# Scheduling hints: a new set of named order edges around the second layer's attention, with the early output-projection products moved to other slots

A Trainium2 kernel in Tile, reviewed for correctness before it was run.

## The reference

~~~python
import math
import jax, jax.numpy as jnp
from jax import lax
import numpy as np
D_MODEL = 1024
BATCH = 1
SEQ = 1024
DEPTH = 2
CHUNK = 64
Q_BLOCK = 128
N_MIXERS = 2
N_A = (DEPTH + 1) // 2
N_B = DEPTH // 2
MLA_HEADS = 8
MLA_NOPE = 128
MLA_ROPE = 64
MLA_V = 128
MLA_Q_RANK = 384
MLA_KV_RANK = 256
MLA_IN = MLA_Q_RANK + MLA_KV_RANK + MLA_ROPE
ROPE_THETA = 10000.0
DIFF_HEADS = 8
DIFF_HEAD_DIM = 64
DIFF_V = 2 * DIFF_HEAD_DIM
DIFF_IN = 3 * DIFF_HEADS * 2 * DIFF_HEAD_DIM
D_FF = -(-8 * D_MODEL // (3 * 256)) * 256
ALPHA = (2 * DEPTH) ** 0.25
BETA = (8 * DEPTH) ** -0.25
LN_EPS = 1e-5
RMS_EPS = 1e-6
NEG_BIG = -1e30
kernel_name = "hybrid_mla_diffattn_deepnorm_encoder"
def _layernorm(x, g, b):
    x32 = x.astype(jnp.float32)
    mu = jnp.mean(x32, axis=-1, keepdims=True)
    var = jnp.mean(jnp.square(x32 - mu), axis=-1, keepdims=True)
    y = (x32 - mu) * lax.rsqrt(var + LN_EPS) * g.astype(jnp.float32) + b.astype(jnp.float32)
    return y.astype(x.dtype)
def _rmsnorm(x, g):
    x32 = x.astype(jnp.float32)
    y = x32 * lax.rsqrt(jnp.mean(jnp.square(x32), axis=-1, keepdims=True) + RMS_EPS)
    return (y * g.astype(jnp.float32)).astype(x.dtype)
def _chunk_mask(q_start, seq):
    q_idx = q_start + jnp.arange(Q_BLOCK)
    k_idx = jnp.arange(seq)
    return (k_idx[None, :] // CHUNK) <= (q_idx[:, None] // CHUNK)
def _rope_tables(seq, dtype):
    inv_freq = ROPE_THETA ** (-jnp.arange(0, MLA_ROPE, 2, dtype=jnp.float32) / MLA_ROPE)
    ang = jnp.arange(seq, dtype=jnp.float32)[:, None] * inv_freq[None, :]
    return jnp.cos(ang).astype(dtype), jnp.sin(ang).astype(dtype)
def _apply_rope(x, cos, sin):
    x1, x2 = jnp.split(x, 2, axis=-1)
    return jnp.concatenate([x1 * cos - x2 * sin, x1 * sin + x2 * cos], axis=-1)
def _to_blocks(t, n_blocks):
    b = t.shape[0]
    t = t.reshape((b, n_blocks, Q_BLOCK) + t.shape[2:])
    return jnp.moveaxis(t, 1, 0)
def _from_blocks(t):
    t = jnp.moveaxis(t, 0, 1)
    return t.reshape((t.shape[0], t.shape[1] * t.shape[2]) + t.shape[3:])
def _mla_mixer(x, w_in, g_q, g_kv, w_uq, w_ukv, w_o):
    b, s, _ = x.shape
    h = x @ w_in
    c_q, c_kv, k_rope = jnp.split(h, [MLA_Q_RANK, MLA_Q_RANK + MLA_KV_RANK], axis=-1)
    c_q = _rmsnorm(c_q, g_q)
    c_kv = _rmsnorm(c_kv, g_kv)
    q = (c_q @ w_uq).reshape(b, s, MLA_HEADS, MLA_NOPE + MLA_ROPE)
    q_nope, q_rope = q[..., :MLA_NOPE], q[..., MLA_NOPE:]
    kv = (c_kv @ w_ukv).reshape(b, s, MLA_HEADS, MLA_NOPE + MLA_V)
    k_nope, v = kv[..., :MLA_NOPE], kv[..., MLA_NOPE:]
    cos, sin = _rope_tables(s, x.dtype)
    q_rope = _apply_rope(q_rope, cos[:, None, :], sin[:, None, :])
    k_rope = _apply_rope(k_rope, cos, sin)
    scale = (MLA_NOPE + MLA_ROPE) ** -0.5
    n_blocks = s // Q_BLOCK
    def block(args):
        i, qn_b, qr_b = args
        logits = (jnp.einsum('bqhd,bkhd->bhqk', qn_b, k_nope, preferred_element_type=jnp.float32)
                  + jnp.einsum('bqhd,bkd->bhqk', qr_b, k_rope, preferred_element_type=jnp.float32))
        logits = jnp.where(_chunk_mask(i * Q_BLOCK, s), logits * scale, NEG_BIG)
        p = jax.nn.softmax(logits, axis=-1)
        o = jnp.einsum('bhqk,bkhd->bqhd', p.astype(v.dtype), v, preferred_element_type=jnp.float32)
        return o.astype(x.dtype)
    o = lax.map(block, (jnp.arange(n_blocks), _to_blocks(q_nope, n_blocks), _to_blocks(q_rope, n_blocks)))
    o = _from_blocks(o).reshape(b, s, MLA_HEADS * MLA_V)
    return o @ w_o
def _diff_mixer(x, w_in, lam_q1, lam_k1, lam_q2, lam_k2, g_sub, w_o, lambda_init):
    b, s, _ = x.shape
    qk_w = DIFF_HEADS * 2 * DIFF_HEAD_DIM
    h = x @ w_in
    q, k, v = jnp.split(h, [qk_w, 2 * qk_w], axis=-1)
    q = q.reshape(b, s, DIFF_HEADS, 2, DIFF_HEAD_DIM)
    k = k.reshape(b, s, DIFF_HEADS, 2, DIFF_HEAD_DIM)
    v = v.reshape(b, s, DIFF_HEADS, DIFF_V)
    f32 = jnp.float32
    lam = (jnp.exp(jnp.sum(lam_q1.astype(f32) * lam_k1.astype(f32)))
           - jnp.exp(jnp.sum(lam_q2.astype(f32) * lam_k2.astype(f32))) + lambda_init)
    slopes = jnp.exp2(-8.0 * jnp.arange(1, DIFF_HEADS + 1, dtype=f32) / DIFF_HEADS)
    scale = DIFF_HEAD_DIM ** -0.5
    n_blocks = s // Q_BLOCK
    k_pos = jnp.arange(s)
    def block(args):
        i, q_b = args
        q_pos = i * Q_BLOCK + jnp.arange(Q_BLOCK)
        dist = jnp.abs(q_pos[:, None] - k_pos[None, :]).astype(f32)
        logits = jnp.einsum('bqhmd,bkhmd->bmhqk', q_b, k, preferred_element_type=f32) * scale
        logits = logits - slopes[:, None, None] * dist
        logits = jnp.where(_chunk_mask(i * Q_BLOCK, s), logits, NEG_BIG)
        p = jax.nn.softmax(logits, axis=-1)
        a = p[:, 0] - lam * p[:, 1]
        o = jnp.einsum('bhqk,bkhe->bqhe', a.astype(v.dtype), v, preferred_element_type=f32)
        return o.astype(x.dtype)
    o = lax.map(block, (jnp.arange(n_blocks), _to_blocks(q, n_blocks)))
    o = _from_blocks(o)
    o = _rmsnorm(o, g_sub) * (1.0 - lambda_init)
    return o.reshape(b, s, DIFF_HEADS * DIFF_V) @ w_o
def _swiglu(x, w_gu, w_down):
    gate, up = jnp.split(x @ w_gu, 2, axis=-1)
    return (jax.nn.silu(gate) * up) @ w_down
def setup_inputs(seed: int = 0) -> dict:
    key = jax.random.key(seed)
    ks = jax.random.split(key, 24)
    n = jax.random.normal
    f = jnp.float32
    d = D_MODEL
    return {
        "x": n(ks[0], (BATCH, SEQ, d), f),
        "mla_w_in": n(ks[1], (N_A, d, MLA_IN), f) * d ** -0.5,
        "mla_g_q": 1.0 + 0.02 * n(ks[2], (N_A, MLA_Q_RANK), f),
        "mla_g_kv": 1.0 + 0.02 * n(ks[3], (N_A, MLA_KV_RANK), f),
        "mla_w_uq": n(ks[4], (N_A, MLA_Q_RANK, MLA_HEADS * (MLA_NOPE + MLA_ROPE)), f) * MLA_Q_RANK ** -0.5,
        "mla_w_ukv": n(ks[5], (N_A, MLA_KV_RANK, MLA_HEADS * (MLA_NOPE + MLA_V)), f) * MLA_KV_RANK ** -0.5,
        "mla_w_o": n(ks[6], (N_A, MLA_HEADS * MLA_V, d), f) * (MLA_HEADS * MLA_V) ** -0.5 * BETA,
        "diff_w_in": n(ks[7], (N_B, d, DIFF_IN), f) * d ** -0.5,
        "diff_lam_q1": 0.1 * n(ks[8], (N_B, DIFF_HEAD_DIM), f),
        "diff_lam_k1": 0.1 * n(ks[9], (N_B, DIFF_HEAD_DIM), f),
        "diff_lam_q2": 0.1 * n(ks[10], (N_B, DIFF_HEAD_DIM), f),
        "diff_lam_k2": 0.1 * n(ks[11], (N_B, DIFF_HEAD_DIM), f),
        "diff_g_sub": 1.0 + 0.02 * n(ks[12], (N_B, DIFF_V), f),
        "diff_w_o": n(ks[13], (N_B, DIFF_HEADS * DIFF_V, d), f) * (DIFF_HEADS * DIFF_V) ** -0.5 * BETA,
        "ln_mix_g": 1.0 + 0.02 * n(ks[14], (DEPTH, d), f),
        "ln_mix_b": 0.02 * n(ks[15], (DEPTH, d), f),
        "ffn_w_gu": n(ks[16], (DEPTH, d, 2 * D_FF), f) * d ** -0.5,
        "ffn_w_down": n(ks[17], (DEPTH, D_FF, d), f) * D_FF ** -0.5 * BETA,
        "ln_ffn_g": 1.0 + 0.02 * n(ks[18], (DEPTH, d), f),
        "ln_ffn_b": 0.02 * n(ks[19], (DEPTH, d), f),
    }
def reference(x, mla_w_in, mla_g_q, mla_g_kv, mla_w_uq, mla_w_ukv, mla_w_o,
              diff_w_in, diff_lam_q1, diff_lam_k1, diff_lam_q2, diff_lam_k2, diff_g_sub, diff_w_o,
              ln_mix_g, ln_mix_b, ffn_w_gu, ffn_w_down, ln_ffn_g, ln_ffn_b):
    h = x
    for i in range(DEPTH):
        j = i // N_MIXERS
        if i % N_MIXERS == 0:
            mix = _mla_mixer(h, mla_w_in[j], mla_g_q[j], mla_g_kv[j], mla_w_uq[j], mla_w_ukv[j], mla_w_o[j])
        else:
            lambda_init = 0.8 - 0.6 * math.exp(-0.3 * i)
            mix = _diff_mixer(h, diff_w_in[j], diff_lam_q1[j], diff_lam_k1[j], diff_lam_q2[j], diff_lam_k2[j],
                              diff_g_sub[j], diff_w_o[j], lambda_init)
        h = _layernorm(ALPHA * h + mix, ln_mix_g[i], ln_mix_b[i])
        h = _layernorm(ALPHA * h + _swiglu(h, ffn_w_gu[i], ffn_w_down[i]), ln_ffn_g[i], ln_ffn_b[i])
    return h
_drawn_inputs = setup_inputs
def setup_inputs(seed=0):
    import zlib
    import numpy as np
    out = dict(_drawn_inputs(seed))
    spreads = {}
    factors = {'mla_g_q': 8.0, 'mla_g_kv': 8.0, 'diff_lam_k1': 8.0, 'diff_lam_q2': 8.0, 'diff_g_sub': 8.0}
    for name, (base, spread) in spreads.items():
        noise = np.random.default_rng([zlib.crc32(name.encode()), seed]).standard_normal(out[name].shape)
        drawn = base * np.exp(spread * noise) if base else spread * noise
        out[name] = __import__('jax').numpy.asarray(drawn.astype(out[name].dtype))
    for name, factor in factors.items():
        out[name] = (out[name] * factor).astype(out[name].dtype)
    return out
~~~

## The kernel before

This version passed the check below.

Parts that the change does not touch are left out, as marked.

~~~python
import itertools
import math
from contextlib import ExitStack
import concourse.bass as bass
import concourse.tile as tile
from concourse import mybir
from concourse._compat import with_exitstack
F32 = mybir.dt.float32
F32R = mybir.dt.float32r
AF = mybir.ActivationFunctionType
ALU = mybir.AluOpType
PSUM = bass.MemoryType.PSUM
DRAM = bass.MemoryType.DRAM
P = 128
S = 1024
D = 1024
NTB = S // P
KD = D // P
H = 8
RQ = 384
RKV = 256
NQ = RQ // P
NKV = RKV // P
ROPE = 64
DFF = 2816
NFF = DFF // P
ALPHA = 4.0 ** 0.25
LN_EPS = 1e-5
RMS_EPS = 1e-6
MLA_SCALE = float(192.0 ** -0.5)
LAMBDA_INIT = 0.8 - 0.6 * math.exp(-0.3)
BIGF = 3.0e38
PS_BUFS = (4, 2, 2)
PS_BUFS_A = (2, 3, 3)
PS_BUFS_B = (3, 2, 2, 1)
LAST_ORDER = (6, 7, 4, 5, 2, 3, 0, 1)
# ... lines 37 to 69 left out
):
    nc = tc.nc
    V, A, G, T = nc.vector, nc.scalar, nc.gpsimd, nc.tensor
    cp = ctx.enter_context(tc.tile_pool(name="cp", bufs=1))
    sp = ctx.enter_context(tc.tile_pool(name="sp", bufs=8))
    ident = cp.tile([P, P], F32, tag="ident", name="ident")
    ones = cp.tile([P, P], F32, tag="ones", name="ones")
    cst = cp.tile([P, 48], F32, tag="cst", name="cst")
    edge = ctx.enter_context(tc.tile_pool(name="edge", bufs=1, side="right"))
    late = edge.tile([P, 504], F32, tag="edge", name="edge")
    wp = ctx.enter_context(tc.tile_pool(name="wp", bufs=3))
    big = ctx.enter_context(tc.tile_pool(name="big", bufs=5))
    apart = ctx.enter_context(tc.tile_pool(name="apart", bufs=1))
    ps, ps_bufs, ps_stack = None, None, None
    def banks(name, bufs):
# ... lines 85 to 88 left out
        ps = ps_stack.enter_context(tc.tile_pool(name=name, bufs=1, space=PSUM, reuse_waits="tile"))
    banks("ps0", PS_BUFS_A)
    dr = ctx.enter_context(tc.tile_pool(name="dr", bufs=1, space=DRAM))
# ... lines 92 to 98 left out
    def big_tile(name, dt=F32R):
        return big.tile([P, 2, 1024], dt, tag="big", name=name)
    def ps_s(name):
        return ps.tile([P, 512], F32, tag="s", bufs=ps_bufs[0], name=name)
    def ps_m(name):
        return ps.tile([P, 512], F32, tag="m", bufs=ps_bufs[1], name=name)
    def ps_t(name):
        return ps.tile([P, 512], F32, tag="t", bufs=ps_bufs[2], name=name)
    def ps_o(name):
        return ps.tile([P, 512], F32, tag="o", bufs=ps_bufs[3], name=name) if len(ps_bufs) > 3 else ps_m(name)
    def spin(n, name):
        t = ps_s(name)
        for i in range(n):
            T.matmul(t[:, :P], ones, ones, start=True, stop=True)
    def small(name, n=1):
        return sp.tile([P, 2], F32, tag="small", name=name, bufs=22)[:, :n]
    newest = {}
    def load_w(src, cols, name, hi=None, lo=None, eng=None, raw=None, after=()):
        if raw is None:
            raw = wp.tile([P, 1024], F32, tag="wr", bufs=2, name=f"r_{name}")
        newest["weight load"] = nc.sync.dma_start(raw[:, :cols], src).ins
        if hi is None:
            hi = wp.tile([P, 1024], F32R, tag="wh", name=f"h_{name}")
            lo = wp.tile([P, 1024], F32R, tag="wl", name=f"l_{name}")
# ... lines 123 to 128 left out
    def load_pairs(src, name):
        raw = wp.tile([P, 1024], F32, tag="wr", bufs=2, name=f"r_{name}")
        nc.sync.dma_start(raw, src)
        rows = []
        for i, tag in enumerate(("wh", "wl")):
            t = wp.tile([P, 2, 2, 256], F32R, tag=tag, name=f"{tag[1]}_{name}")
# ... lines 135 to 139 left out
    def mm3(ps_out, pairs):
        n = len(pairs)
        for i, (lh, ll, rh, rl) in enumerate(pairs):
            T.matmul(ps_out, lh, rh, start=(i == 0), stop=False)
            T.matmul(ps_out, lh, rl, start=False, stop=False)
            T.matmul(ps_out, ll, rh, start=False, stop=(i == n - 1))
    def tr(ps_out, in_):
        return T.transpose(ps_out, in_, ident).ins
    def bcast_row(pool, src, n, name, tag, eng=None):
        t = pool.tile([P, n], F32, tag=tag, name=name, bufs=1)
        (eng or nc.gpsimd).dma_start(t, src.partition_broadcast(P))
        return t
    def behind(i, j):
        tc.add_manual_dep(
            i, j.name,
            mybir.DependencyInfo(mybir.DependencyClass.NoSync, mybir.DependencyReason.DATA),
            reason="kept in program order",
        )
    marks, kept = {}, (
        ('score b7_4_1 1 0', 'out 6 1 2'),
        ('score b7_5_0 0 0', 'score b7_4_1 1 1'),
        ('turn b6_7 0', 'out 6 0 1'),
    )
    def mark(key, i):
        marks[key] = i
        for a, b in kept:
            if key in (a, b) and a in marks and b in marks:
                behind(marks[a], marks[b])
        return i
    def layer_norm(z, sums, junk, y, g, b, name, dst):
# ... lines 170 to 173 left out
        squares = [
            A.activation(
                junk[i], z[:, i * 512:(i + 1) * 512], AF.Square,
                bias=nmu[:, 0:1], scale=1.0 / 32, accum_out=ssq[:, i:i + 1],
            )
            for i in range(2)
# ... lines 180 to 187 left out
        return squares[0].ins, centred.ins
    def to_xT(y, xT, tb, name, where):
        hf, c = tb // 4, (tb % 4) * P
        for kq in range(0, KD, 4):
# ... lines 192 to 194 left out
            pv = pt.rearrange("p (k t) -> p k t", k=4)
            hi = xT[0][hf][:, kq:kq + 4, c:c + P]
            lo = xT[1][hf][:, kq:kq + 4, c:c + P]
            A.copy(hi, pv)
            newest["xT"] = V.tensor_tensor(lo, pv, f32(hi), ALU.subtract).ins
    def new_xT(pool, name):
        t = {
            (p, hf): pool.tile([P, KD, 512], F32R, tag=f"xT{p}{hf}", name=f"xT{p}{hf}_{name}")
# ... lines 203 to 205 left out
    def softmax_block(lp, q_pass, s_bias, i, scale, name):
# ... lines 207 to 209 left out
        l = lp.tile([P, 1024], F32, tag="l", name=f"l_{name}")
        mx = BIGF
        for b in range(nb):
            s = ps_s(f"s_{name}_{b}")
            ks = slice(b * w, (b + 1) * w)
            for j, (lh, rh) in enumerate(q_pass):
                one = T.matmul(s[:, :w], lh, rh[:, ks], start=(j == 0), stop=(j == len(q_pass) - 1))
                mark(f"score {name} {b} {j}", one.ins)
            bv = s_bias[:, 896 - P * i + b * w:896 - P * i + (b + 1) * w]
            m = small(f"mx_{name}_{b}")
            V.tensor_tensor_reduce(l[:, ks], s[:, :w], bv, -scale, mx, ALU.add, ALU.min, m)
            mx = m
        sm = small(f"sm_{name}")
        newest["exp"] = A.activation(l[:, :n], l[:, :n], AF.Exp, bias=mx, scale=-1.0, accum_out=sm).ins
        r = small(f"r_{name}")
        V.reciprocal(r, sm)
        return l, r
    def transpose_block(ptp, pts, l, i, name):
        qc = (i % 2) * P
        for jq in range(i // 4 + 1):
            nj = min(4, i + 1 - 4 * jq)
            pt = ps_t(f"pt_{name}_{jq}")
            for jj in range(nj):
                j = 4 * jq + jj
                mark(f"turn {name} {j}", tr(pt[:, jj * P:(jj + 1) * P], l[:, j * P:(j + 1) * P]))
            for jp in range(2 * jq, 2 * jq + (nj + 1) // 2):
                n = min(2, i + 1 - 2 * jp)
                if i % 2 == 0:
                    pts[jp] = ptp.tile([P, 2, 2, 256], F32R, tag="pt", name=f"pt_{name}_{jp}")
# ... lines 239 to 245 left out
    def pv_group(pts, g, v_of, name):
        po = ps_o(f"o_{name}").rearrange("p (a q) -> p a q", a=2)
        nj = 2 * g + 2
        for j in range(nj):
            pt = pts[j // 2][:, :, j % 2]
            vh, vl = v_of(j)
            c = slice(P, 256) if j == nj - 1 else slice(0, 256)
            T.matmul(po[:, :, c], vh, pt[:, :, c], start=(j == 0), stop=False, skip_group_check=True)
            T.matmul(po[:, 0, c], vl, pt[:, 0, c], start=False, stop=(j == nj - 1), skip_group_check=True)
        return po
    def attention(score, turn, mix, fill, la, hp):
        blocks = [(h, i) for h in range(H - 1) for i in range(NTB)] + [(H - 1, i) for i in LAST_ORDER]
        for fn in fill.get(-1, ()):
            fn()
        for b in range(la):
            score(*blocks[b])
        for b, (h, i) in enumerate(blocks):
            if b and i % 2 == 0:
                mix(blocks[b - 1][0], blocks[b - 1][1] // 2)
            if b + la < len(blocks):
                with tc.high_priority(hp[0]):
                    score(*blocks[b + la])
            with tc.high_priority(hp[1]):
                turn(h, i)
            for fn in fill.get(b, ()):
                fn()
        mix(blocks[-1][0], blocks[-1][1] // 2)
    class FirstBlock:
        HEADS = 6
# ... lines 275 to 277 left out
        def weight(self, h, after=(), pool=None):
# ... lines 279 to 282 left out
            elif h == 6:
                t = pool.tile([P, 2, D], F32R, tag=f"wo{h}", name=f"wo0_{h}", bufs=1)
# ... lines 285 to 288 left out
        def load(self, hs):
            if hs.start == 0:
                self.of = apart.tile([P, H - 1, P], F32, tag="of", name="of_first")
                t = apart.tile([P, 2, D], F32R, tag="oh", name="oh_first")
# ... lines 293 to 306 left out
    def product(m, ot, wo, nh, h0, h1, after=None):
        c = slice(nh * 512, nh * 512 + 512)
        for h in range(h0, h1):
            for a, w in ((0, 0), (0, 1), (1, 0)):
                i = T.matmul(
                    m, ot[:, a, h, :], wo[h][w][:, c], start=(h == 0 and (a, w) == (0, 0)),
                    stop=(h == H - 1 and a == 1), skip_group_check=True,
                ).ins
                if after is not None and (h, a, w) == (0, 0, 0):
                    behind(i, after)
        return i
    def out_proj(side, first, x_src, x_dst, lng, lnb, xo):
        with tc.tile_pool(name="op0", bufs=2, side=side, reuse_waits="tile") as pool:
            g = bcast_row(pool, lng, D, "mg0", "g")
            b = bcast_row(pool, lnb, D, "mb0", "b")
            for h in range(first.HEADS, H):
                first.weight(h, ("hi", "scale"), pool)
            prev = last = None
            for tb in LAST_ORDER:
                nm = f"a0_{tb}"
                ot = first.ot
                if prev is not None:
                    of = pool.tile([P, H, P], F32, tag="of", name=f"of_{nm}", bufs=2)
                    loaded = nc.sync.dma_start(of, first.source(tb)).ins
                    ot = pool.tile([P, 2, D], F32R, tag="oh", name=f"oh_{nm}").rearrange("p a (h q) -> p a h q", h=H)
# ... lines 332 to 337 left out
                zy = pool.tile([P, 2, D], F32, tag="zy", name=f"zy_{nm}")
# ... lines 339 to 361 left out
    class OutProj:
        HEADS = H - 2
        def __init__(self, side, w_dr, o_dram, o_here, x_src, x_dst, scale):
            self.st = ExitStack()
            self.pool = self.st.enter_context(tc.tile_pool(name="op1", bufs=2, side=side, reuse_waits="tile"))
            self.o_dram, self.o_here, self.x_src, self.x_dst, self.scale = o_dram, o_here, x_src, x_dst, scale
            self.oh, self.z, self.sums, self.m = {}, {}, {}, {}
            def pooled(tag, name):
                return self.pool.tile([P, 2, D], F32R, tag=tag, name=name, bufs=1)
            def wo_load(h):
# ... lines 372 to 374 left out
                else:
                    wo[h] = [wp.tile([P, D], F32R, tag=f"w{p}", name=f"w{p}o1_{h}") for p in "hl"]
# ... lines 377 to 383 left out
            self.gb = self.pool.tile([P, 2, D], F32, tag="gb", name="gb1", bufs=1)
# ... lines 385 to 398 left out
        def of(self, tb):
            nm = f"a1_{tb}"
            first = tb in LAST_ORDER[:2]
            if tb == LAST_ORDER[0]:
                hl = [wp.tile([P, D], F32R, tag=f"w{p}", name=f"o{p}_{nm}") for p in "hl"]
            elif first:
                hl = [self.oh_b[:, p] for p in range(2)]
            elif LAST_ORDER.index(tb) % 2:
                t = self.pool.tile([P, 2, D], F32R, tag="oh", name=f"oh_{nm}", bufs=1)
# ... lines 408 to 415 left out
        def z_load(self, tb):
            nm = f"a1_{tb}"
            if tb in LAST_ORDER[:2]:
                z = wp.tile([P, D], F32, tag="wr", name=f"z_{nm}", bufs=2)
# ... lines 420 to 425 left out
        def split(self, tb, hs, o):
            oh, ol = (t[:, hs] for t in self.oh[tb])
            A.activation(oh, o, AF.Copy, scale=self.scale)
            V.scalar_tensor_tensor(ol, o, self.scale, f32(oh), ALU.mult, ALU.subtract)
        def product(self, tb, nh, heads, stop):
            if (tb, nh) not in self.m:
# ... lines 432 to 436 left out
            for h in heads:
                for a, w in ((oh, 0), (oh, 1), (ol, 0)):
                    i = T.matmul(
                        m, a[:, h, :], self.wo[h][w][:, c], start=(start and h == heads[0] and a is oh and w == 0),
                        stop=(stop and h == heads[-1] and a is ol), skip_group_check=True,
                    )
                mark(f"out {tb} {nh} {h}", i.ins)
        def added(self, tb, nh, scale, last):
            z, c = self.z[tb][0], slice(nh * 512, nh * 512 + 512)
            kw = {"accum_out": self.sums[tb][:, nh:nh + 1]} if last else {}
            V.scalar_tensor_tensor(z[:, c], z[:, c], scale, self.m[tb, nh], ALU.mult, ALU.add, **kw)
        def early(self, tb, heads):
            for nh in range(2):
                self.product(tb, nh, heads, heads[-1] == self.HEADS - 1)
            if heads[-1] == self.HEADS - 1:
                for nh in range(2):
                    self.added(tb, nh, ALPHA, False)
                    del self.m[tb, nh]
        def late(self, tb):
            self.split(tb, slice(self.HEADS, H), self.o_here(tb))
            first = tb in LAST_ORDER[:2]
            for nh in range(2):
                self.product(tb, nh, range(self.HEADS if first else 0, H), True)
                self.added(tb, nh, 1.0 if first else ALPHA, True)
        def rest(self, lng, lnb, xo):
            gb = self.gb
# ... lines 463 to 495 left out
    def new_x(pools, name):
        xo = {}
        for kh in range(2):
            xo[kh, 0] = [
                pools[0].tile([P, 4, 512], F32R, tag=f"x{p}{kh}", name=f"x{p}{kh}_{name}", bufs=1) for p in "hl"
            ]
        for tag, pool, keys in (("ra", pools[1], ((1, 0), (1, 1))), ("rb", pools[2], ((0, 0), (0, 1)))):
            for kh, th in keys:
                xo["r", kh, th] = pool.tile([P, 4, 512], F32, tag=tag, name=f"xr{kh}{th}_{name}", bufs=2)
# ... lines 505 to 509 left out
    def op_unit(src, eng, name, tags=("wh", "wl"), pool=None):
# ... lines 511 to 513 left out
        t = where.tile([P, 2, 512], F32R, tag=tag, name=f"op_{name}", bufs=6 if pool is where else 3)
# ... lines 515 to 518 left out
    def ffn(side, xo, xst, pending, layer, x_src, x_dst, lng, lnb, next_x):
        nm = f"f{layer}"
        h_dr = [dr.tile([7, P, 4, 512], F32, name=f"h_dr{layer}_{g}") for g in range(3)]
        xst[2].close()
        st = ExitStack()
        pool = st.enter_context(tc.tile_pool(name=f"ff{layer}", bufs=1, side=side, reuse_waits="tile"))
        pool4 = st.enter_context(tc.tile_pool(name=f"ft{layer}", bufs=1, side=swap(side), reuse_waits="tile"))
# ... lines 526 to 529 left out
        pg_dr = dr.tile([npre // 2, P, 4, 512], F32, name=f"pg_dr{layer}")
# ... lines 531 to 533 left out
        def product(o, w, x, first):
            for k in range(4):
                kc = slice(k * P, (k + 1) * P)
                for a, b in ((0, 0), (0, 1), (1, 0)):
                    T.matmul(
                        o, w[:, a, kc], x[b][:, k, :], start=(first and k == 0 and (a, b) == (0, 0)),
                        stop=(k == 3 and a == 1), skip_group_check=True,
                    )
        def load(n):
# ... lines 543 to 548 left out
        def load_pre(n, eng):
            if n % 2 == 0:
                pg[n // 2] = big_tile(f"pg{layer}_{n}", F32).rearrange("p a (b c) -> p (a b) c", b=2)
            t = wp.tile([P, 2, 512], F32, tag="wr", name=f"gp{layer}_{n}", bufs=2)
# ... lines 553 to 562 left out
        def prepare(n, pr):
# ... lines 564 to 569 left out
            if pr == ("5" if n < 2 else "6"):
# ... lines 571 to 573 left out
                elif n in (3, 4):
                    behind(i, newest["sum", n - 3])
                elif n == 5:
                    behind(i, newest["low", 3])
# ... lines 578 to 582 left out
            if pr == "7":
                s3 = wp.tile([P, 2, 512], F32, tag="wr", name=f"s3_{layer}_{n}", bufs=2)[:, 0]
# ... lines 585 to 593 left out
        def consume(n, pr):
# ... lines 595 to 624 left out
            elif pr == "6":
                i = V.tensor_tensor(u2, p1, acc[n, "b"], ALU.add).ins
                if n == 1:
                    newest["sum", 0] = i
            elif pr == "7":
                i = V.tensor_tensor(u3, p1, acc[n, "b"], ALU.add).ins
                if n == 1:
                    newest["sum", 1] = i
                if n < 2:
                    V.tensor_tensor(u3, u3, acc[n, "cs"][0], ALU.add)
# ... lines 635 to 638 left out
            elif pr == "4":
                if n < NFF - 1:
                    newest["pg sum"] = V.tensor_tensor(p1, p1, acc[n, "b"], ALU.add).ins
            else:
                V.tensor_tensor(u2, u2, acc[n, "c"], ALU.add)
# ... lines 644 to 650 left out
        def new_tmp(n):
# ... lines 652 to 654 left out
            tmp[n] = pool_a.tile([P, 4, 512], F32, tag="ra", name=f"tmp{layer}_{n}", bufs=2)
# ... lines 656 to 711 left out
        for key, where in (("t2", pool), ("t1", pool), ("b22", pool), ("t3", pool), ("t4", pool4)):
            xs[key] = [
                where.tile([P, 4, 512], F32R, tag=f"{key}{p}", name=f"{key}{p}_{nm}") for p in "hl"
# ... lines 715 to 763 left out
        pool = st.enter_context(tc.tile_pool(name=f"fd{layer}", bufs=1, side=side, reuse_waits="tile"))
        stx = ExitStack()
        poolh = stx.enter_context(tc.tile_pool(name=f"fh{layer}", bufs=2, side=swap(side), reuse_waits="tile"))
        poolx = stx.enter_context(tc.tile_pool(name=f"fx{layer}", bufs=1, side=swap(side), reuse_waits="tile"))
# ... lines 768 to 771 left out
        tt = {
            j: poolx.tile([P, 2, 512], F32, tag=f"tt{j}", name=f"tt{layer}_{j}")
# ... lines 774 to 781 left out
        def from_h(s, name, tags=tags):
            for gi, (j0, j1) in enumerate(groups):
                r = poolh.tile([P, 4, 512], F32, tag="rawh", name=f"rh{layer}_{name}_{gi}")
# ... lines 785 to 829 left out
        def t4():
            for j, r in enumerate(w_block(1, lo_half, "t4")):
# ... lines 832 to 841 left out
                t = poolx.tile([P, 2, 512], F32R, tag=f"tt{j}", name=f"wt4{layer}_{j}")
# ... lines 843 to 866 left out
        def rows(half, tb):
            return tb + 4 - 4 * half
        def added(half, cs, o, tb, acc=None, scale=1.0):
            n = rows(half, tb)
            banks_read.append(V.scalar_tensor_tensor(
# ... lines 872 to 882 left out
        for tb in range(4):
            z[tb] = pool.tile([P, D], F32, tag="zd", name=f"z{layer}_{tb}", bufs=4)
# ... lines 885 to 894 left out
        for tb in range(4, 8):
            z[tb] = pool.tile([P, D], F32, tag="zu", name=f"z{layer}_{tb}", bufs=4)
# ... lines 897 to 915 left out
        for t in range(4):
            added(0, hi_half, y4[t], t)
            added(1, hi_half, y4[t], t)
        whole(x4, from_h(1, "2"), block(1, lo_half, "b21"), False)
        for t in range(4):
            added(0, lo_half, x4[t], t, 0, ALPHA)
        y4 = accumulators("w", "y")
        whole(y4, from_h(4, "6"), t2(), True)
        for t in range(4):
            added(0, hi_half, y4[t], t)
        x4 = accumulators("v", "x")
        whole(x4, from_h(6, "3"), block(1, hi_half, "b22"), True)
        for t in range(4):
            added(0, hi_half, x4[t], t, 1)
            finish(4 + t, [x4[t], x4[t]])
        whole(y4, from_h(5, "7"), t3(), False, 2)
        for t in range(4):
            added(1, hi_half, y4[t], t, 1)
        new, rest, normed = None, [], []
        if next_x is None:
            hs, ws = [], []
            for h, w in zip(from_h(2, "4"), t4()):
                hs.append(h)
                ws.append(w)
                for t in range(4 if len(hs) < 3 else 2):
                    i = step(y4[t], h, w, t, False, len(hs) == 11)
            stx.close()
            for t in range(2, 4):
                for j in range(2, 11):
                    i = step(y4[t], hs[j], ws[j], t, False, j == 10, i)
            ys = [big_tile(f"y_{nm}_{i}", F32) for i in range(2)]
            order = []
# ... lines 948 to 955 left out
            def squares(t, k, junk, after=None):
# ... lines 957 to 963 left out
                i = A.activation(
                    junk, src, AF.Square, bias=nm2[t][:, d], scale=1.0 / 32, accum_out=ssq[t][:, c],
                ).ins
                if after is not None:
# ... lines 968 to 991 left out
            def centred(t, k=None):
                c = slice(0, D) if k is None else (lo_half, hi_half)[k]
                on_v(V.scalar_tensor_tensor(y[t][:, c], z[t][:, c], nmu[t], g[:, c], ALU.add, ALU.mult))
            def scale(t):
                e = between[t][:, 1:2]
                ve = small(f"ve_{nm}_{t}")
# ... lines 998 to 1007 left out
            centred(0)
            scale(0)
            centred(1)
            scale(1)
            done(0)
            add(2)
            centred(2)
            scale(2)
            done(1)
            done(2)
# ... lines 1018 to 1020 left out
        else:
            gb = big_tile(f"gb_{nm}", F32)
            for i, src in enumerate((lng, lnb)):
                nc.gpsimd.dma_start(gb[:, i], src.partition_broadcast(P))
            whole(y4, from_h(2, "4", ("o",)), t4(), False)
            stx.close()
            new, xT_lows = next_x(), []
            with tc.high_priority(60):
                for t in range(4, 8):
                    to_xT(z[t], new, t, f"{nm}_{t}", (ps_s, ps_s))
                    xT_lows.append(newest["xT"])
            yb = [big_tile(f"y_{nm}_{i}", F32) for i in range(2)]
            junk = wp.tile([P, 2, 512], F32, tag="wr", name=f"junk_{nm}", bufs=2)
# ... lines 1034 to 1054 left out
    o_dr = [dr.tile([H, P, 256], F32, name=f"o_dr_{g}") for g in range(4)]
    on_dr = dr.tile([H - 2, P, 2, S], F32, name="on_dr")
    zero_dr = dr.tile([P, 512], F32, name="zero_dr")
    wo_dr = [dr.tile([P, 2, D], F32, name=f"wo_dr{h}") for h in range(H)]
    xs_dr = [dr.tile([S, D], F32, name=f"xs_dr{l}") for l in range(3)]
    lat4 = [[big_tile(f"c{p}{hf}").rearrange("p a (b t) -> p (a b) t", b=2) for hf in range(2)] for p in range(2)]
    ast = ExitStack()
    krp = ast.enter_context(tc.tile_pool(name="krp", bufs=1))
    lat2 = [big_tile("ck_hi"), krp.tile([P, 2, S], F32R, tag="cklo", name="ck_lo")]
    kr1, kr2 = lat2[0][:, 1], lat2[1][:, 1]
    ba, cos, sin = (krp.tile([P, S], F32, tag=t, name=t) for t in ("ba", "cos", "sin"))
# ... lines 1066 to 1069 left out
    with tc.tile_pool(name="a0", bufs=2, side="right") as pool:
        xs, win = {}, []
        def load_x(tb, i=0, n=1, queue=nc.sync, cast=None):
            if tb not in xs:
                xs[tb] = (
                    pool.tile([P, D], F32R, tag="xh", name=f"xh{tb}", bufs=3),
                    pool.tile([P, D], F32R, tag="xl", name=f"xl{tb}", bufs=3),
                    pool.tile([P, D], F32, tag="x", name=f"x_{tb}", bufs=3),
# ... lines 1078 to 1083 left out
        def load_w_in(k):
            hi = pool.tile([P, 704], F32R, tag=f"wih{k}", name=f"wih{k}", bufs=1)
            lo = pool.tile([P, 704], F32R, tag=f"wil{k}", name=f"wil{k}", bufs=1)
            raw = pool.tile([P, 704], F32, tag="wraw", name=f"wraw{k}", bufs=5)
# ... lines 1088 to 1108 left out
        kt = pool.tile([P, NTB, P], F32, tag="kt", name="kt", bufs=1)
        nc.sync.dma_start(kt, c_krope)
        def project(tbs):
            ms = [(ps_m(f"hq{tb}"), ps_t(f"hk{tb}")) for tb in tbs]
            for k in range(KD):
                kc = slice(k * P, (k + 1) * P)
                wh, wl = win[k]
                for tb, (hq, hk) in zip(tbs, ms):
                    xh, xl, _ = xs[tb]
                    three = [(xh, wh, k == 0, False), (xh, wl, False, False), (xl, wh, False, k == KD - 1)]
                    if k == 0 and len(tbs) > 1:
                        three[1:] = three[:0:-1]
# ... lines 1121 to 1124 left out
        def latents(tb, hq, hk):
            junk = pool.tile([P, 384], F32, tag="junk", name=f"junk{tb}")
# ... lines 1127 to 1134 left out
            cn = pool.tile([P, 768], F32, tag="cn", name=f"cn{tb}")
            ra = pool.tile([P, 64], F32, tag="ra", name=f"ra{tb}")
            rb = pool.tile([P, 64], F32, tag="rb", name=f"rb{tb}")
# ... lines 1138 to 1176 left out
    def make_late():
        V.tensor_scalar(gs, gs, 1.0 - LAMBDA_INIT, None, ALU.mult)
        for i in range(2):
            V.tensor_tensor(lv[2 * i], lv[2 * i], lv[2 * i + 1], ALU.mult)
            V.tensor_reduce(dots[:, i:i + 1], lv[2 * i], mybir.AxisListType.X, ALU.add)
        A.activation(dots, dots, AF.Exp)
        V.tensor_tensor(nlam, dots[:, 1:2], dots[:, 0:1], ALU.subtract)
        V.tensor_scalar(nlam, nlam, -LAMBDA_INIT, None, ALU.add)
    with ast as st:
        pool = st.enter_context(tc.tile_pool(name="a1", bufs=2, reuse_waits="tile"))
        vp = st.enter_context(tc.tile_pool(name="a1v", bufs=12, side="right", reuse_waits="tile"))
        lp = st.enter_context(tc.tile_pool(name="a1l", bufs=4, side="right", reuse_waits="tile"))
        ptp = st.enter_context(tc.tile_pool(name="a1p", bufs=5, side="right", reuse_waits="tile"))
        vt, qr, qn, kn, wts, lt, pts, obs, roped = {}, {}, {}, {}, {}, {}, {}, {}, {}
        def q_rope(pr, hf):
# ... lines 1192 to 1199 left out
            ra = pool.tile([P, 512], F32, tag="qra", name=f"qra{pr}_{hf}", bufs=1)
            rb = pool.tile([P, 512], F32, tag="qrb", name=f"qrb{pr}_{hf}", bufs=1)
# ... lines 1202 to 1205 left out
            for k in range(2):
                qr[2 * pr + k, hf] = pool.tile([P, 512], F32R, tag=f"qr{k}", name=f"qr{k}_{pr}_{hf}", bufs=3)
# ... lines 1208 to 1219 left out
        def values(pr, tb):
# ... lines 1221 to 1227 left out
            vh = vp.tile([P, 256], F32R, tag="vh", name=f"vh{pr}_{tb}")
            vl = vp.tile([P, 256], F32R, tag="vl", name=f"vl{pr}_{tb}")
# ... lines 1230 to 1232 left out
        def q_nope(h, hf):
# ... lines 1234 to 1240 left out
            qh = pool.tile([P, 512], F32R, tag="qh", name=f"qh{h}_{hf}", bufs=3)
            ql = pool.tile([P, 512], F32R, tag="ql", name=f"ql{h}_{hf}", bufs=3)
# ... lines 1243 to 1245 left out
        def k_nope(h, hf):
            wh, wl = wts["h", h]
            if hf == 0:
                kn[h] = tuple(pool.tile([P, S], F32R, tag=f"kn{p}", name=f"kn{p}_{h}") for p in range(2))
# ... lines 1250 to 1260 left out
        def score_a(h, i):
# ... lines 1262 to 1268 left out
            n = (i + 1) * P
            newest["scale"] = G.tensor_scalar(l[:, :n], l[:, :n], r, 1.0, ALU.mult, ALU.mult).ins
            lt[h, i] = l
        def turn_a(h, i):
            transpose_block(ptp, pts.setdefault((h, i // 2), {}), lt.pop((h, i)), i, f"a{h}_{i}")
        def mix_a(h, g):
            hc = slice((h % 2) * P, (h % 2) * P + P)
            po = pv_group(pts.pop((h, g)), g, lambda j: tuple(v[:, hc] for v in vt[h // 2, j]), f"a{h}_{g}")
            ob = obs[g] = vp.tile([P, 256], F32, tag="ob", name=f"ob{h}_{g}", bufs=2)
            V.tensor_reduce(ob, po.rearrange("p a q -> p q a"), mybir.AxisListType.X, ALU.add)
            nc.sync.dma_start(o_dr[g][h], ob)
        fill = {}
# ... lines 1281 to 1307 left out
        def store_zeros():
            t = wp.tile([P, 1024], F32R, tag="wl", name="zeros")
# ... lines 1310 to 1325 left out
    def x_pools(name, side):
        stacks = [ExitStack() for _ in range(3)]
        pools = [
            x.enter_context(tc.tile_pool(name=f"{n}{name}", bufs=1, side=side, reuse_waits="tile"))
# ... lines 1330 to 1333 left out
    def next_x(after=()):
# ... lines 1335 to 1339 left out
        pool = xst.enter_context(tc.tile_pool(name="xp0", bufs=1, side="right", reuse_waits="tile"))
# ... lines 1341 to 1344 left out
    banks("ps2", PS_BUFS)
    xT, rest, normed = ffn("left", xo, stacks, pending, 0, xs_dr[0], xs_dr[1], ln_ffn_g[0], ln_ffn_b[0], next_x)
    banks("ps3", PS_BUFS_B)
    with ExitStack() as st:
        lp = st.enter_context(tc.tile_pool(name="b1l", bufs=5, reuse_waits="tile"))
        pool = st.enter_context(tc.tile_pool(name="b1", bufs=2, reuse_waits="tile"))
        ptp = st.enter_context(tc.tile_pool(name="b1p", bufs=4, reuse_waits="tile"))
        bb = pool.tile([P, S], F32, tag="bb", name="bb", bufs=1)
# ... lines 1353 to 1358 left out
        q_lo = [qt[1][:, 1]] + [pool.tile([P, S], F32R, tag=f"ql{j}", name=f"ql{j}", bufs=1) for j in range(2)]
        for ql in q_lo:
            for mp in range(2):
                b = slice(64 - mp * 64, 128 - mp * 64)
                nc.sync.dma_start(f32(ql[b, mp * 512:mp * 512 + 512]), zero_dr[b])
        def values_b(pr, tb):
            if ("v", pr) not in wts:
                wts["v", pr] = [
                    w for kh in range(2) for w in load_pairs(w_b_v[pr, kh], f"wbv{pr}_{kh}")
                ]
            w = wts["v", pr]
            hf, c = tb // 4, slice((tb % 4) * P, (tb % 4) * P + P)
            m = ps_m(f"bv{pr}_{tb}")
            m = m.rearrange("p (a c) -> p a c", a=2)
            for k in range(KD):
                T.matmul(m, xT[0][hf][:, k, c], w[k], start=(k == 0), stop=False, skip_group_check=True)
                T.matmul(m[:, 0], xT[1][hf][:, k, c], w[k][:, 0], start=False, stop=(k == KD - 1),
                         skip_group_check=True)
            vh = pool.tile([P, 256], F32R, tag="vh", name=f"bvh{pr}_{tb}", bufs=10)
            vl = pool.tile([P, 256], F32R, tag="vl", name=f"bvl{pr}_{tb}", bufs=10)
            t = late[:, :256]
            i = V.tensor_reduce(t, m.rearrange("p a c -> p c a"), mybir.AxisListType.X, ALU.add)
            A.copy(vh, t)
            G.tensor_tensor(vl, t, f32(vh), ALU.subtract)
            vt[pr, tb] = (vh, vl)
            return i.ins
        def proj_b(h, which, hf):
# ... lines 1386 to 1389 left out
            m = ps_m(f"bp{h}_{which}_{hf}")
            mm3(m, [(wh[:, k * P:k * P + P], wl[:, k * P:k * P + P], xT[0][hf][:, k, :], xT[1][hf][:, k, :])
                    for k in range(KD)])
            sc = float(2.0 ** (h + 1) / 8.0)
            if which == 0:
                j = 2 * h + (hf if h < H - 1 else 1 - hf)
                q2, ql = q_slot[h, hf] = q_hi[j % 3], q_lo[j % 3]
                for mp in range(2):
                    a = slice(mp * 64, mp * 64 + 64)
                    b = slice(64 - mp * 64, 128 - mp * 64)
                    qh = q2[:, mp * 512:mp * 512 + 512]
                    A.activation(qh[a], m[a, :], AF.Copy, scale=sc)
                    V.scalar_tensor_tensor(
                        ql[a, mp * 512:mp * 512 + 512], m[a, :], sc, f32(qh[a]), ALU.mult, ALU.subtract
                    )
                    nc.gpsimd.dma_start(qh[b], qh[a])
            else:
                for mp in range(2):
                    a = slice(mp * 64, mp * 64 + 64)
                    b = slice(64 - mp * 64, 128 - mp * 64)
                    k = kt[h % 2][:, mp]
                    A.copy(k[a, hs], m[a, :])
                    V.tensor_tensor(k[b, hs], m[a, :], f32(k[a, hs]), ALU.subtract)
        def score_b(h, i):
            c = slice((i % 4) * P, (i % 4) * P + P)
            n = (i + 1) * P
            (q2, ql), k = q_slot[h, i // 4], kt[h % 2]
            (l0, r0), (l1, r1) = [
                softmax_block(
# ... lines 1419 to 1426 left out
            lt[h, i] = l0
        def turn_b(h, i):
            transpose_block(ptp, pts.setdefault((h, i // 2), {}), lt.pop((h, i)), i, f"b{h}_{i}")
        def mix_b(h, g):
            hc = slice((h % 2) * P, (h % 2) * P + P)
            po = pv_group(pts.pop((h, g)), g, lambda j: tuple(v[:, hc] for v in vt[h // 2, j]), f"b{h}_{g}")
            V.tensor_reduce(o_rows(h, g), po.rearrange("p a q -> p q a"), mybir.AxisListType.X, ALU.add)
        def o_rows(h, g, n=1):
            return ob[:, h % 2, g * 256:(g + n) * 256]
        def last_rows(tb):
            return ob[:, :, tb * P:(tb + 1) * P]
        def norm_b(h, g0=0, g1=4):
            t = lp.tile([P, S], F32, tag="l", name=f"sq{h}_{g0}")
            sqs[h, g0] = [(t[:, (g - g0) * 256:min(g + 2, g1) * 256 - g0 * 256],
                           o_rows(h, g, min(2, g1 - g))) for g in range(g0, g1, 2)]
            for sq, o in sqs[h, g0]:
                A.activation(sq, o, AF.Square)
        def norm_b2(h, g0=0, g1=4):
            parts = []
            for i, (sq, o) in enumerate(sqs.pop((h, g0))):
                m = ps_s(f"ms{h}_{g0}_{i}")[:, :sq.shape[1]]
                T.matmul(m, ones, sq, start=True, stop=True)
                parts.append((sq, o, m))
            for r, _, m in parts:
                A.activation(r, m, AF.Ln, bias=eps_rms, scale=1.0)
            for r, o, _ in parts:
                A.activation(r, r, AF.Exp, scale=-0.5)
                G.tensor_tensor(o, o, r, ALU.mult)
        def store_b(h):
            t = apart.tile([P, 2, S], F32R, tag="oh", name=f"on{h}")
            for i in range(2):
                c = slice(i * 512, (i + 1) * 512)
                o = o_rows(h, 2 * i, 2)
                A.activation(t[:, 0, c], o, AF.Copy, scale=gs)
                V.scalar_tensor_tensor(t[:, 1, c], o, gs, f32(t[:, 0, c]), ALU.mult, ALU.subtract)
            nc.sync.dma_start(on_dr[h], f32(t))
# ... lines 1463 to 1465 left out
        def table():
            tc.keep_in_program_order(A.add_instruction(mybir.InstLoadActFuncSet(
                name=nc.get_next_instruction_name(), act_func_set_id=6, engine=mybir.EngineType.Activation)))
        def first_values():
            for tb in range(4, 8):
# ... lines 1471 to 1503 left out
        def begin_out():
            xst.close()
            proj.append(OutProj("right", wo_dr, on_dr, last_rows, xs_dr[1], xs_dr[2], gs))
        b = 8 * (H - 1) - 2
        at(b - 1, begin_out)
        for slot, what, args in (
            (1, "early", (first, (0, 1))), (1, "early", (first, (2, 3))), (4, "early", (first, (4, 5))),
            (6, "early", (second, (0, 1, 2))), (7, "early", (second, (3, 4, 5))),
            (8, "late", (first,)),
        ):
            at(b + slot, lambda what, *a: getattr(proj[0], what)(*a), what, *args)
        attention(score_b, turn_b, mix_b, fill, 2, (0, 60))
        norm_b(H - 1, 0, 2)
# ... lines 1517 to 1522 left out
def kernel(**inputs):
# ... lines 1524 to 1589 left out
    }
    nc = bacc.Bacc("TRN2", target_bir_lowering=False, num_devices=1, dynamic_dma_scratch_size=2048)
    dram, args = {}, []
    for name, v in arrays.items():
        v = cc(v)
        dram[f"in_{name}"] = v
        args.append(nc.dram_tensor(f"in_{name}", v.shape, mybir.dt.from_np(v.dtype), kind="ExternalInput").ap())
    args.append(nc.dram_tensor("out_0_dram", (S, D), F32, kind="ExternalOutput").ap())
    with tile.TileContext(nc, schedule_with_timeline_sim=True) as tc:
        trunk(tc, *args)
    r = run_bass_kernel_spmd(nc, [dram], core_ids=[0])
    return r.results[0]["out_0_dram"].reshape(1, S, D)
~~~

## The change

The change retunes the order in which the scheduler places work in the differential-attention phase. It drops the three old order edges around the last head. It adds one edge that lets the second map's first score reduction run before the first map's reciprocal in head 0, block 6, so that the Vector engine need not idle while the exponential finishes. It spreads the first early output-projection products over slots 2, 3 and 4, and names more instructions so that further edges can be tried. The arithmetic is unchanged.

~~~diff
--- before.py
+++ after.py
@@ -155,11 +155,9 @@
             mybir.DependencyInfo(mybir.DependencyClass.NoSync, mybir.DependencyReason.DATA),
             reason="kept in program order",
         )
     marks, kept = {}, (
-        ('score b7_4_1 1 0', 'out 6 1 2'),
-        ('score b7_5_0 0 0', 'score b7_4_1 1 1'),
-        ('turn b6_7 0', 'out 6 0 1'),
+        ('sum b0_6_0', 'max b0_6_1 0'),
     )
     def mark(key, i):
         marks[key] = i
         for a, b in kept:
@@ -216,14 +214,14 @@
                 one = T.matmul(s[:, :w], lh, rh[:, ks], start=(j == 0), stop=(j == len(q_pass) - 1))
                 mark(f"score {name} {b} {j}", one.ins)
             bv = s_bias[:, 896 - P * i + b * w:896 - P * i + (b + 1) * w]
             m = small(f"mx_{name}_{b}")
-            V.tensor_tensor_reduce(l[:, ks], s[:, :w], bv, -scale, mx, ALU.add, ALU.min, m)
+            mark(f"max {name} {b}", V.tensor_tensor_reduce(l[:, ks], s[:, :w], bv, -scale, mx, ALU.add, ALU.min, m).ins)
             mx = m
         sm = small(f"sm_{name}")
         newest["exp"] = A.activation(l[:, :n], l[:, :n], AF.Exp, bias=mx, scale=-1.0, accum_out=sm).ins
         r = small(f"r_{name}")
-        V.reciprocal(r, sm)
+        mark(f"sum {name}", V.reciprocal(r, sm).ins)
         return l, r
     def transpose_block(ptp, pts, l, i, name):
         qc = (i % 2) * P
         for jq in range(i // 4 + 1):
@@ -1370,9 +1368,10 @@
             hf, c = tb // 4, slice((tb % 4) * P, (tb % 4) * P + P)
             m = ps_m(f"bv{pr}_{tb}")
             m = m.rearrange("p (a c) -> p a c", a=2)
             for k in range(KD):
-                T.matmul(m, xT[0][hf][:, k, c], w[k], start=(k == 0), stop=False, skip_group_check=True)
+                i = T.matmul(m, xT[0][hf][:, k, c], w[k], start=(k == 0), stop=False, skip_group_check=True)
+                mark(f"value {pr} {tb} {k}", i.ins)
                 T.matmul(m[:, 0], xT[1][hf][:, k, c], w[k][:, 0], start=False, stop=(k == KD - 1),
                          skip_group_check=True)
             vh = pool.tile([P, 256], F32R, tag="vh", name=f"bvh{pr}_{tb}", bufs=10)
             vl = pool.tile([P, 256], F32R, tag="vl", name=f"bvl{pr}_{tb}", bufs=10)
@@ -1408,9 +1407,9 @@
                     a = slice(mp * 64, mp * 64 + 64)
                     b = slice(64 - mp * 64, 128 - mp * 64)
                     k = kt[h % 2][:, mp]
                     A.copy(k[a, hs], m[a, :])
-                    V.tensor_tensor(k[b, hs], m[a, :], f32(k[a, hs]), ALU.subtract)
+                    mark(f"keys {h} {hf} {mp}", V.tensor_tensor(k[b, hs], m[a, :], f32(k[a, hs]), ALU.subtract).ins)
         def score_b(h, i):
             c = slice((i % 4) * P, (i % 4) * P + P)
             n = (i + 1) * P
             (q2, ql), k = q_slot[h, i // 4], kt[h % 2]
@@ -1429,9 +1428,10 @@
             transpose_block(ptp, pts.setdefault((h, i // 2), {}), lt.pop((h, i)), i, f"b{h}_{i}")
         def mix_b(h, g):
             hc = slice((h % 2) * P, (h % 2) * P + P)
             po = pv_group(pts.pop((h, g)), g, lambda j: tuple(v[:, hc] for v in vt[h // 2, j]), f"b{h}_{g}")
-            V.tensor_reduce(o_rows(h, g), po.rearrange("p a q -> p q a"), mybir.AxisListType.X, ALU.add)
+            i = V.tensor_reduce(o_rows(h, g), po.rearrange("p a q -> p q a"), mybir.AxisListType.X, ALU.add)
+            mark(f"mixed {h} {g}", i.ins)
         def o_rows(h, g, n=1):
             return ob[:, h % 2, g * 256:(g + n) * 256]
         def last_rows(tb):
             return ob[:, :, tb * P:(tb + 1) * P]
@@ -1506,9 +1506,9 @@
             proj.append(OutProj("right", wo_dr, on_dr, last_rows, xs_dr[1], xs_dr[2], gs))
         b = 8 * (H - 1) - 2
         at(b - 1, begin_out)
         for slot, what, args in (
-            (1, "early", (first, (0, 1))), (1, "early", (first, (2, 3))), (4, "early", (first, (4, 5))),
+            (2, "early", (first, (0, 1))), (3, "early", (first, (2, 3))), (4, "early", (first, (4, 5))),
             (6, "early", (second, (0, 1, 2))), (7, "early", (second, (3, 4, 5))),
             (8, "late", (first,)),
         ):
             at(b + slot, lambda what, *a: getattr(proj[0], what)(*a), what, *args)
~~~

## The check

The check is the build for the chip, then a run in the instruction-level simulator with its race detector on. The run must end, and the outputs must be finite and agree with the reference within bounds. The ways it can end:

A. it passes
B. a data race: two accesses to the same memory (SBUF, PSUM or DRAM) that nothing orders, a PSUM bank conflict among them
C. a semaphore race: a wait that different increments can meet, or an increment or clear that is not ordered with a wait and can change what the wait sees
D. deadlock or hang: instructions wait on each other for ever, whether the build finds the cycle, the simulator stops, or the run times out
E. NaN or inf turns up in an output or on the way
F. wrong values: finite, but they differ from the reference by more than the check allows
G. a read of memory that was never written or still holds another tile's data, or an access out of bounds
H. the build refuses the kernel: no space, an operand or instruction that the hardware rules do not allow, or a check of the builder such as low-precision accumulation
I. the chip stops the program with an error

## The review, before the run

**Direction of the new edge.** `behind(i, j)` calls `tc.add_manual_dep(i, j.name, ...)`. Callers such as `behind(i, after)` and `behind(i, newest["low", 3])` pass the newer instruction first and an already traced one second. So `i` runs after `j`.

`mark` calls `behind(marks[a], marks[b])`, so `('sum b0_6_0', 'max b0_6_1 0')` puts the reciprocal of map 0 after the first `tensor_tensor_reduce` of map 1. The old keys such as `score b7_4_1 1 0` show that softmax names have the form `b{h}_{i}_{map}`. Both keys therefore occur, and the edge is live.

**Trace order.** `score_b` builds map 0 and then map 1. Map 0 ends with `r = small(...)` and the reciprocal. Map 1 begins with `m = small(...)` and its reduction. The edge therefore runs against the order of the code.

That alone is not fatal. The removed pair `('turn b6_7 0', 'out 6 0 1')` also did so: the turn is traced at b = 55, before that slot's fill. Its two instructions write PSUM tiles of different purpose, with `ps_t` for the turn, and neither needs the other.

**Slots of `small`: the least trusted place.** `small` always uses `tag="small"` in pool `sp`, with 22 slots. For b0_6, n = 7·128 = 896, so there are two banks per map. First writes in code order are:
- mx_b0_6_0_0 and mx_b0_6_0_1, by the reductions
- sm_b0_6_0, by the Exp through `accum_out`
- r_b0_6_0, by the reciprocal
- mx_b0_6_1_0, by the reduction marked `max b0_6_1 0`

Tiles of one tag are first written in code order. So mx_b0_6_1_0 cannot get its slot until the reciprocal has been placed for r_b0_6_0. The new edge says the reciprocal cannot be placed until that reduction has been. Each waits for the other.

Free slots do not help, because the conflict is over order and not over count. NoSync does not help either, because the edge still constrains the scheduler. The build should find no ready instruction that can break the cycle.

**Other dependencies of the pair.** The first reduction of map 1 takes `mx = BIGF`, a constant, so it reads nothing from map 0. Its `l` tile and score bank do not need map 0's reciprocal. Without the shared tag the swap would be legal.

**Moved early products.** With b = 54, the products move from fills 55, 55, 58 to 56, 57, 58. Head order stays 0–1, 2–3, 4–5. The start flag depends on `h == heads[0]` within the unshown setup, and `early` closes the group at `heads[-1] == self.HEADS - 1`. The accumulators are held over a shorter span than before. `begin_out` at 53 still precedes them, and `late` at 62 still follows. Safe.

**Removed edges.** They were NoSync ordering hints. Data dependencies and bank waits come from the tile accesses, so their removal opens no race.

**New marks.** In `values_b`, `i` is rebound to the reduction before `return i.ins`, so the returned value is as before. The marks in `mix_b` and on the keys only record instructions, and no other pair in `kept` uses them. Safe.

**Numerics, shapes and uninitialised reads.** No operand, dtype, scale or access pattern changes. `sm` is still written by Exp before the reciprocal reads it. Semaphores are generated from dependencies, so no hand count changes.

**What would make it pass.** The scheduler would have to let mx_b0_6_1_0 take a slot ahead of r_b0_6_0. Only then would the swap be a harmless reorder on Vector.

Chances: A 22%, B 1%, C 1%, D 71%, E 0.5%, F 1%, G 1%, H 2%, I 0.5%.

Forecast: D.

## The result

The version deadlocked.

~~~text
DeadlockException: Deadlock detected!
Tile s_b0_7_0_1_10653 (needed by I-10654, InstMatmult from kernel.py::214) is waiting for a slot of tag 's' of pool 'ps3' (bufs=3); all of that tag's slots are held by s_b0_6_1_0_10615, s_b0_6_1_1_10620, s_b0_7_0_0_10648.
Tile bv1_1_11134 (needed by I-11135, InstMatmult from kernel.py::1372) is waiting for a slot of tag 'm' of pool 'ps3' (bufs=2); all of that tag's slots are held by bp2_0_0_11021, bp2_0_1_11103.
Tile h_wb3_0_11662 (needed by I-11664, InstTensorCopy from kernel.py::123) is waiting for a slot of tag 'wh' of pool 'wp' (bufs=3); all of that tag's slots are held by h_wb2_1_11268, h_wbv1_0_10928, h_wbv1_1_10936.
Tile r_wbv2_0_12144 (needed by I-12145, InstDMACopy from kernel.py::131) is waiting for a slot of tag 'wr' of pool 'wp' (bufs=2); all of that tag's slots are held by r_wb3_0_11660, r_wb3_1_11911.
If the tiles on a line above must be live at the same time, raise bufs= for their tag or give some of them another tag.
  line 1598, in kernel: with tile.TileContext(nc, schedule_with_timeline_sim=True) as tc:
~~~

## The repair

A later version passed the same check. Against the failing version:

~~~diff
--- before.py
+++ after.py
@@ -150,19 +150,19 @@
         (eng or nc.gpsimd).dma_start(t, src.partition_broadcast(P))
         return t
     def behind(i, j):
         tc.add_manual_dep(
             i, j.name,
             mybir.DependencyInfo(mybir.DependencyClass.NoSync, mybir.DependencyReason.DATA),
             reason="kept in program order",
         )
     marks, kept = {}, (
-        ('sum b0_6_0', 'max b0_6_1 0'),
+        ('mixed 4 2', 'keys 5 1 1'),
     )
     def mark(key, i):
         marks[key] = i
         for a, b in kept:
             if key in (a, b) and a in marks and b in marks:
                 behind(marks[a], marks[b])
         return i
     def layer_norm(z, sums, junk, y, g, b, name, dst):
         nmu = small(f"nmu_{name}", 2)
~~~

## Why

**The lines.** `('sum b0_6_0', 'max b0_6_1 0')` in `kept` makes `mark` call `behind(marks[a], marks[b])`. This places the reciprocal of head 0, block 6, map 0 behind the first reduction of map 1. In the code the reciprocal comes first, because `score_b` runs `softmax_block` for map 0 and then for map 1.

Both instructions make the first write to a tile of one tag. `r = small(f"r_{name}")` is written by the reciprocal, and `m = small(f"mx_{name}_{b}")` is written by the reduction. `small` always uses `tag="small"`, and tiles of one tag are first written in code order.

**The cycle.** The relevant code order is r_b0_6_0, then mx_b0_6_1_0.
- The reduction must wait until r_b0_6_0 has been written, by the tag order.
- The reciprocal must wait for the reduction, by the edge.

Neither can be placed. No count of slots enters into it: `bufs=22` could be any number. This fits the message, which lists tiles whose tag is full and names no tile of `small`.

**From the cycle to the message.** `PS_BUFS_B = (3, 2, 2, 1)` gives tag `s` three banks and tag `m` two, as printed.

In code order come s_b0_6_1_0 and s_b0_6_1_1 (block 6, map 1), then s_b0_7_0_0 and s_b0_7_0_1 (block 7, map 0). The first two hold banks until their reductions read them, and the reduction for s_b0_6_1_0 is the stuck one. With s_b0_7_0_0 holding the third bank, s_b0_7_0_1 finds none.

The `m` line follows by counting. The tile bp2_0_0 is `proj_b(2, 0, 0)`, so j = 4 and it writes query slot 4 % 3 = 1. Head 0, half 1 has j = 1, the same slot, and its scores for blocks 4 to 7 read it; those of block 7 cannot finish. The tile bp2_0_1 has j = 5, slot 2, which head 1, half 0 (j = 2) uses. Those scores come after block 7 of head 0 in tag `s`. So both `m` banks stay held, and bv1_1, later in code order, waits.

The `wh` and `wr` lines are consistent with the same stall. The value weights h_wbv1_0 and h_wbv1_1 are held for bv1 products that cannot run, and h_wb3_0 waits behind them. The raw tiles r_wb3_0 and r_wb3_1 are loaded but not all copied out, and r_wbv2_0 waits. Some of the lines that issue these loads are left out.

**The repair.** The only changed line replaces the pair by `('mixed 4 2', 'keys 5 1 1')`. Dropping the old pair removes one half of the cycle, which is a cure and not a silencing. The new pair joins a reduction into `ob` and a subtraction into `kt`. Neither makes a first write in `small`. It is a different scheduling hint and, by this account, not needed for the cure; a version with `kept` empty was not run.

The extra `mark` calls, the dropping of the three old pairs and the products moved to slots 2 and 3 all remain in the version that passed, so without the new edge they do not cause the fault.

The message suggests raising `bufs=`. More banks for `s` would delay the jam but leave the cycle in place (not run). Another likely cure is a separate tag for the `r_` tiles, which would free them from the order of the `mx_` tiles (not run).

**Not settled.** The message names neither the reciprocal, the reduction nor the edge. The edge is pinned by the repair. The tag order as the other half comes from the allocation rule, and no visible line shows another dependence from the reciprocal to the reduction.

## On a chip

No program reached a chip: the build raised the exception while leaving the `TileContext`, so the fault costs a build and nothing else. Nothing shown says that the swapped order would do harm if it could be scheduled; the visible code gives the two instructions no data in common.

## The review in hindsight

The review was right, and the deciding step was to ask which tiles the two ends of the edge write first. It listed the first writes under `tag="small"` in code order and concluded that "mx_b0_6_1_0 cannot get its slot until the reciprocal has been placed for r_b0_6_0. The new edge says the reciprocal cannot be placed until that reduction has been."

Two supporting steps held as well. It read the direction of `behind` from its other callers. It also did not condemn the edge merely for running against code order: the removed pair `('turn b6_7 0', 'out 6 0 1')` did that too in a version that passed. Its turn makes the first write to a tile of tag `t`; the lines that give the product's tile its tag are left out, but by the tag rule that tag must be another one, since the version passed.

It cleared the moved early products and the new marks, and both stayed in the version that passed. Its remark that free slots do not help fits the absence of `small` from the printed message.

## What to carry to other kernels

When a manual order edge runs against the order of the code, list the tiles to which each end makes the first write, with their pools and tags. If one tag of one pool is on both lists, the edge contradicts the tag's own order, and no number of slots cures it. In a deadlock message made of full tags, take the oldest holder in code order and ask why its reader has not run: the printed waits may all be consequences, and the tag in the cycle may not be printed.
